# A change to a kernel

A Trainium2 kernel in raw Bass. Each change is traced through the code before it is run; then its result is given, and at the end why.

## The inputs

From the reference program:

~~~python
D_MODEL = 1024
BATCH = 1
SEQ = 512
DEPTH = 2
ATT_HEADS = 8
ATT_KV_GROUPS = 2
ATT_HPG = ATT_HEADS // ATT_KV_GROUPS
HEAD_DIM = 64
D_ATT = ATT_HEADS * HEAD_DIM
D_KV = ATT_KV_GROUPS * HEAD_DIM
N_BRANCH = 3
CMP_LEN = 32
CMP_STRIDE = 16
CMP_HIDDEN = 256
SLC_BLOCK = 64
SLC_TOPN = 16
WINDOW = 512
Q_BLOCK = 128
SEL_FORCE = 1.0e4
REL_BUCKETS = 32
REL_MAX_DIST = 128
GMLP_GROUPS = 4
GMLP_GROUP_DIM = 64
D_GMLP = GMLP_GROUPS * GMLP_GROUP_DIM
GMLP_CHUNK = 128
SSM_HEADS = 4
SSM_HEAD_DIM = 64
D_SSM = SSM_HEADS * SSM_HEAD_DIM
SSM_GROUPS = 2
SSM_STATE = 128
SSM_CONV = 4
SSM_CHUNK = 256
D_XBC = D_SSM + 2 * SSM_GROUPS * SSM_STATE
D_MIX = D_ATT + D_GMLP + D_SSM
D_ATT_IN = D_ATT + 6 * D_KV + ATT_HEADS * N_BRANCH
D_GMLP_IN = 2 * D_GMLP
D_SSM_IN = D_SSM + D_XBC + SSM_HEADS
D_IN = D_ATT_IN + D_GMLP_IN + D_SSM_IN
D_FF = 2816
N_SUB = 3
ALPHA = (2 * DEPTH) ** 0.25
BETA = (8 * DEPTH) ** -0.25
LN_EPS = 1e-5
_first_inputs = first_inputs
ROT_DIM = HEAD_DIM // 4
def setup_inputs(seed=0):
    out = dict(first_inputs(seed))
    for name, value in second_inputs(seed + 1).items():
        if name != "x":
            out[name + "_2"] = value
    return out
def setup_inputs(seed=0):
    import zlib
    import numpy as np
    out = dict(_drawn_inputs(seed))
    spreads = {}
    factors = {'norm_g_2': 7.638,
     'fox_q_norm_2': 8.0,
     'fox_k_norm_2': 8.0,
     'dsw_q_norm_2': 8.0,
     'dsw_k_norm_2': 8.0}
    for name, (base, spread) in spreads.items():
        noise = np.random.default_rng([zlib.crc32(name.encode()), seed]).standard_normal(out[name].shape)
        drawn = base * np.exp(spread * noise) if base else spread * noise
        out[name] = __import__('jax').numpy.asarray(drawn.astype(out[name].dtype))
    for name, factor in factors.items():
        out[name] = (out[name] * factor).astype(out[name].dtype)
    return out
~~~

## The kernel

This version passes the check below. Parts that the changes do not touch are left out, as marked.

~~~python
from contextlib import ExitStack
import numpy as np
import concourse.bass as bass
from concourse import mybir
F32 = mybir.dt.float32
F32R = mybir.dt.float32r
I32 = mybir.dt.int32
ALU = mybir.AluOpType
ACT = mybir.ActivationFunctionType
AX = mybir.AxisListType
P = 128
T = 512
TT = T // P
D = 1024
KD = D // P
# ... lines 16 to 22 left out
HD = 64
QSCALE = -(HD ** -0.5)
BIG = 1.0e30
NCMP = 31
CMPW = 64
TOEP = 896
REV = 1024
DIST0 = 511
PAIRS = 8
GROUPS = 3
ZRING = 12
DSW_GROUP0 = LAYERS * 4 * 6 + PAIRS * 2
RAW_SLOTS = 4
# ... lines 36 to 64 left out
        self.before = before
# ... lines 66 to 73 left out
        self.acc = 0
# ... lines 75 to 78 left out
    def add(self, kind, **f):
        n = self.bump(kind)
        s = Step(kind, n, dict(self.count), **f)
        self.steps.append(s)
        return s
# ... lines 84 to 99 left out
def make_plan():
    p = Plan()
    later = []
    filler = []
    owed = []
    def after(k, fn, acc=None):
        later.append([k, fn, acc])
        if acc is not None:
            fill(owed.pop() if owed else 0)
    def fresh(n=1):
        held = [e for e in later if e[2] is not None and e[2] <= p.acc + n - 1 - ACC_BANKS]
        while held:
            later.remove(held[0])
# ... lines 113 to 126 stand in the diff
            later.remove(e)
            e[1]()
    def gemm(src, act, acc, kc=KD, k0=0, start=True, stop=True, reads=None, lead=None, per=0):
        s = p.unit("gemm", src, kc * P, src=src[0], act=act, acc=acc, kc=kc, k0=k0, start=start, stop=stop,
                   reads=reads, lead=lead, batch=None, upto=kc)
        if lead == 2:
# ... lines 133 to 135 left out
        if per and lead is None:
            cut = 1 if per > 4 else 2
# ... lines 138 to 142 left out
        if lead in (0, 1):
# ... lines 144 to 156 left out
    def narrow(src, acc, nc_):
        s = p.unit("gemm", src, KD * nc_, src=src[0], act="h", acc=acc, kc=KD, k0=0, start=True, stop=True,
                   reads=None, lead="narrow", batch=None, nc=nc_)
# ... lines 160 to 167 left out
        for _ in range(min(k, len(p.pending))):
# ... lines 169 to 185 left out
    def project_out(act, srcs, deps, gate, stats):
        last = None
        for d in range(KD):
            a = p.new_acc()
            for j, (src, kc, k0) in enumerate(srcs(d)):
                gemm(src, act, a, kc=kc, k0=k0, start=j == 0, stop=j == len(srcs(d)) - 1,
                     reads=deps(j) if d == 0 else None)
# ... lines 193 to 196 left out
            last = s
        if stats:
            p.add("stat", d=last["d"], r=last.n, src="resid", center=gate is not None)
    def ffn(f, hn, m):
# ... lines 201 to 207 left out
        for t in range(KF):
            if t > 1:
                tiles.append((p.new_acc(), p.new_acc()))
            if t != 1:
                gemm(("ffn13", (f, t, 0)), "h", tiles[t][0], reads=hn if t == 0 else None, lead=0 if t == 0 else None)
            gemm(("ffn13", (f, t, 1)), "h", tiles[t][1], lead=1 if t == 0 else None)
            if t == 0:
                tiles.append((p.new_acc(), p.new_acc()))
                gemm(("ffn13", (f, 1, 0)), "h", tiles[1][0], lead=2)
            gate(t)
            ada(2 if t < 3 else 1)
        ada(24)
# ... lines 220 to 244 stand in the diff
        gcount[0] += 1
        z = (g - DSW_GROUP0 if evac["fam"] == "dsw" else g) % ZRING
        return [dict(j, group=g, z=z, slot=i, evac=dict(evac, g=g, z=z)) for i, j in enumerate(js)]
    def mixout(tile, dst, scale=None, pair=None, src="heads", t=0):
        a = fresh()
        s = p.add("mixout", tile=tile, dst=dst, scale=scale, pair=pair, acc=a, src=src, t=t,
                  hin=p.bump("mixout_hi") if pair is None else None)
        p.read(a, s)
        return s
# ... lines 254 to 259 left out
    hn = norm(False, ("mod", 0), None, stats=False)
    for l in range(LAYERS):
        queue_mod(3 * l + 1)
        ffn(2 * l, hn, 3 * l)
        hn = norm(True, ("mod", 3 * l + 1), 3 * l)
        queue_mod(3 * l + 2)
        def proj(c, lead=None, per=0):
# ... lines 267 to 275 left out
        for f, _ in posts:
# ... lines 277 to 286 left out
        for j in range(2):
            a0, a1 = fresh(2), fresh()
            for q in range(4):
                p.unit("cmp", ("cmp1", (l, j, q)), 1024, split=False, l=l, j=j, q=q, a0=a0, a1=a1)
            s = p.add("cmph", l=l, j=j, a0=a0, a1=a1)
            p.read(a0, s)
            p.read(a1, s)
            a = fresh()
# ... lines 295 to 308 stand in the diff
        drain()
        for hp in range(4):
            mixout(hp, "h")
        p.add("gln", l=l)
        a = [fresh() for _ in range(2)]
# ... lines 314 to 316 left out
        for t in range(2):
            mixout(4 + t, "h", src="gmlp", t=t)
# ... lines 319 to 344 left out
        hn = norm(True, ("mod", 3 * l + 2), 3 * l + 1)
        queue_mod(3 * l + 3)
        ffn(2 * l + 1, hn, 3 * l + 2)
        if l == 0:
            hn = norm(True, ("mod", 3), 2)
        else:
            norm(True, None, 5)
            for d in range(KD):
                p.add("sqx", d=d)
                if d:
# ... lines 355 to 362 stand in the diff
            while squared:
                squared[0]()
            b = flip(a, 0)
            p.add("qkn", acc=b)
            def scale():
                if scale not in squared:
                    return
                squared.remove(scale)
                n = p.add("qks", acc=b, rot=rot, rn=None if rot is None else p.bump("rotated"))
                p.read(b, n)
                if held in later:
# ... lines 374 to 396 stand in the diff
        p.read(a, s)
        fill(owed.pop() if owed else 0)
    def fox_jobs(hp):
        def bias(hh):
# ... lines 401 to 418 stand in the diff
            narrow(("foxf", ()), a, 16)
            a2 = fresh()
# ... lines 421 to 428 stand in the diff
    mo = p.count["mixout"]
    project_out("mix", lambda d: [(("foxo", (d,)), KD, 0)], lambda j: mo - 1,
                gate=None, stats=True)
    hn = norm(False, ("rms", 1), None)
    hd = hn
    p.add("rot")
    def unperm(g, hp, k):
        a, a2 = fresh(2), fresh()
        s = p.add("unperm", dg=g, acc=a, acc2=a2)
        p.read(a, s, 0)
        p.read(a2, s, 1)
    def dsw_jobs(hp, g):
        js = []
# ... lines 442 to 462 stand in the diff
    mo = p.count["blend"]
    project_out("mix", lambda d: [(("dswo", (d,)), KD, 0)], lambda j: mo - 1,
                gate=None, stats=False)
    p.add("finish")
    return p
# ... lines 468 to 472 left out
def program(nc, A, out):
    plan = make_plan()
    units = plan.units
    with ExitStack() as ctx:
# ... lines 477 to 492 left out
        st = sb("st", [P, 8])
# ... lines 494 to 498 left out
        def col(name, i=0, n=1):
# ... lines 500 to 508 left out
        with ExitStack() as one:
# ... lines 510 to 518 left out
            with ExitStack() as two:
# ... lines 520 to 530 left out
                toep = p1("toep_bias", [P, 2, 2, TOEP])
# ... lines 532 to 551 left out
            with ExitStack() as two:
                def p2(name, shape, dt=F32):
                    return two.enter_context(nc.sbuf_tensor(name, shape, dt))
                act_hi["mix"] = p2("mix_hi", [P, KD, T], F32R)
                act_lo["mix"] = p2("mix_lo", [P, KD, T], F32R)
                o3 = p2("o3", [P, GROUPS, TT, P])
# ... lines 558 to 564 stand in the diff
                ss2 = p2("ss2", [P, 8])
                var = p2("var", [P, 8])
                rt = [p2(f"rt{i}", [P, TT, 2, 8]) for i in range(4)]
                fl = p2("fl", [P, TT, 16])
                fl2 = p2("fl2", [P, TT, 16])
                lnz = p2("lnz", [P, 2 * GROUPS, TT])
                lse = p2("lse", [P, 2 * GROUPS, TT])
                rep = p2("rep", [P, TT, P])
                og = p2("og", [P, GROUPS, T])
                lg = p2("lg", [P, GROUPS, T])
                fb = lg[:, 0:2, :]
                crow = og[0:16, 0, :]
                wsum = p2("wsum", [P, T])
# ... lines 578 to 588 left out
        rev_d = nc.dram_tensor("rev_scratch", (8, P, REV), F32)
# ... lines 590 to 595 left out
        def acc(a):
            return acc_bank[a % ACC_BANKS]
# ... lines 598 to 602 left out
        s_toep = [sem(f"toep{i}") for i in range(2)]
# ... lines 604 to 636 left out
        s_qkt_out = sem("qkt_out")
# ... lines 638 to 679 left out
        s_s_ready = sem("s_ready")
        s_scores_mm = sem("scores_mm")
        s_sgate_out = sem("sgate_out")
# ... lines 683 to 701 left out
        s_values_mm = sem("values_mm")
# ... lines 703 to 712 left out
            def link(ins):
                count[0] += 1
                ins.then_inc(s_chain, 1)
                eng.wait_ge(s_chain, count[0])
# ... lines 717 to 725 left out
            return perm_tiles(q2[b:b + HD, s["set"], :], s["dg"])[:, s["i"]]
# ... lines 727 to 738 left out
            return perm_tiles(k2[b:b + HD, s["set"], :], s["dg"])[:, i]
# ... lines 740 to 746 left out
        def job_bias(s):
            i, n = s["i"], job_len(s)
            if s["fam"] == "nsa":
                t = toep[:, (s["h"] // 2) % 2, s["h"] % 2, :]
                if s["br"] == 0:
                    at = 415 - i * P
# ... lines 753 to 775 left out
        def _(sp):
# ... lines 777 to 782 left out
            for src, width, split, u, kind, n in units:
                slot = u % RAW_SLOTS
                if u >= RAW_SLOTS:
                    _, _, s0, _, k0, n0 = units[u - RAW_SLOTS]
# ... lines 787 to 796 left out
                sp.dma_start(raw[slot][:, 0:width], ap).then_inc(s_raw[slot], 16)
# ... lines 798 to 813 left out
        def _(pool):
# ... lines 815 to 826 left out
            for s in plan.steps:
                if s.kind in ("gemm", "ada", "cmp"):
                    while low_at <= ahead[s["u"]]:
                        w_low(low_at)
                        low_at += 1
                elif s.kind == "norm" and s["h"] is not None:
                    h_low(s)
# ... lines 834 to 840 stand in the diff
                while hi_at[0] <= k:
                    j = hi_at[0]
                    u, width = splits[j]
                    loaded(act, u)
                    if j >= SPLIT_SLOTS:
                        act.wait_ge(s_gemm_mm, j - SPLIT_SLOTS + 1)
                    A_(w_hi[j % SPLIT_SLOTS][:, 0:width], raw[u % RAW_SLOTS][:, 0:width], ACT.Copy).then_inc(s_w_hi, 1)
                    hi_at[0] += 1
            def start(s):
                A_(csil[:, :], col("c", 0, KD), ACT.Silu).then_inc(s_csil, 1)
# ... lines 851 to 854 left out
            def load_toep(l, hp):
                act.wait_ge(s_rev_dma, 16)
                for hh in range(2):
                    src = bass.AP(rev_d, (2 * hp + hh) * P * REV + P - 1, [[REV - 1, P], [1, TOEP]])
                    act.dma_start(toep[:, hp % 2, hh, :], src).then_inc(s_toep[hp % 2], 16)
            def unit(s):
                w_high_up_to(ahead[s["u"]])
            def gate(s):
# ... lines 863 to 866 left out
                A_(tmp_a[n % 2][:, :], acc(s["a1"])[:, :], ACT.Silu).then_inc(s_gate_silu, 1)
            def resid(s):
                n, d = s.n, s["d"]
                act.wait_ge(s_gemm_mm, plan.last_gemm[s["acc"]] + 1)
                if s["gate"] is not None:
# ... lines 872 to 875 left out
                    A_(tmp_a[n % 2][:, :], acc(s["acc"])[:, :], ACT.Identity,
                           scale=mod[:, m, 16 + d:17 + d]).then_inc(s_resid_y, 1)
# ... lines 878 to 881 left out
            def square(s, d):
# ... lines 883 to 887 left out
                A_(tmp_b[j % 2][:, :], x[:, d, :], ACT.Square).then_inc(s_square, 1)
# ... lines 889 to 892 left out
            def norm(s):
                hx = s["h"]
                if s["stats"]:
                    act.wait_ge(s_norm_var, s["sn"] + 1)
                    A_(st2[:, 0:4], st2[:, 4:8], ACT.Sqrt,
                           bias=col("eps5") if s["center"] else col("eps6")).then_inc(s_norm_std, 1)
                if hx is not None:
                    for d in range(KD):
# ... lines 901 to 905 left out
                        if hx[0] == "mod":
# ... lines 907 to 909 left out
                            A_(tmp_h[d % 2][:, :], x[:, d, :], ACT.Identity,
                                   scale=modg[:, m, d:d + 1], bias=modg[:, m, 8 + d:9 + d]).then_inc(s_h_act, 1)
                        else:
                            A_(tmp_h[d % 2][:, :], tmp_a[d % 2][:, :], ACT.Identity,
                                   scale=col("norm2", hx[1] * KD + d)).then_inc(s_h_act, 1)
                if s["x"] is not None:
                    for d in range(KD):
                        if hx is None:
                            act.wait_ge(s_norm_t, s["sn"] * KD + d + 1)
                        else:
                            act.wait_ge(s_h_act, s["hn"] * KD + d + 1)
                        A_(x[:, d, :], x[:, d, :], ACT.Identity, scale=col("ln_g", s["x"] * KD + d),
                               bias=col("ln_b", s["x"] * KD + d)).then_inc(s_norm_x, 1)
            def gd(s):
# ... lines 924 to 926 left out
                act.wait_ge(s_gd_x, s.n + 1)
                link(A_(gates[:, :, :], ps[:, :, 0:24], ACT.Sigmoid))
                link(A_(dtmp2[:, :, :], dtmp[:, :, :], ACT.Abs))
                link(A_(dtmp2[:, :, :], dtmp2[:, :, :], ACT.Exp, scale=-1.0))
                link(A_(dtmp2[:, :, :], dtmp2[:, :, :], ACT.Ln, bias=1.0))
# ... lines 932 to 937 stand in the diff
                if not proj_on_act(c):
                    return
                if s["flat"]:
                    act.wait_ge(s_flip_mm, plan.flipped[s["acc"]] + 1)
                else:
                    act.wait_ge(s_gemm_mm, plan.last_gemm[s["acc"]] + 1)
                if c < 4:
                    A_(q1[:, c, :], ps[:, :], ACT.Copy, scale=QSCALE).then_inc(s_proj_act, 1)
                elif c < 16:
                    dst = (ug, vg, zg)[(c - 10) // 2][:, :, (c % 2) * P:(c % 2 + 1) * P]
                    src = ps[:, :].rearrange("p (t c) -> p t c", t=TT)
                    A_(dst, src, ACT.Silu if c >= 14 else ACT.Gelu_apprx_tanh).then_inc(s_proj_act, 1)
                else:
# ... lines 951 to 953 left out
                    A_(xpad[:, 3:T + 3], ps[:, :], ACT.Copy).then_inc(s_proj_act, 1)
                    act.wait_ge(s_conv, k + 1)
                    A_(xbc[:, c - 16, :], xbc[:, c - 16, :], ACT.Silu,
                           bias=col("conv_b", l * 6 + c - 16)).then_inc(s_xbc, 1)
            def cmph(s):
                act.wait_ge(s_cmph_b, s.n + 1)
                if s.n >= 1:
                    act.wait_ge(s_cmpo_mm, s.n)
# ... lines 962 to 968 stand in the diff
                act.wait_ge(s_gemm_mm, plan.last_gemm[s["acc"]] + 1)
                act.wait_ge(s_stat_mm, s.before["stat"])
                if n >= 2:
                    act.wait_ge(s_flip_mm, n - 1)
                A_(tmp_f[n % 2][:, :], acc(s["acc"])[:, :], ACT.Copy).then_inc(s_flip_copy, 1)
            def softmax(s):
                j, L = s.n, job_len(s)
                g, i = s["z"], s["slot"]
                act.wait_ge(s_s_ready, j + 1)
                if j >= 3:
                    act.wait_ge(s_turn_mm, j - 2)
                if s["slot"] == 0 and s["group"] >= 4:
                    act.wait_ge(s_heads_done, s["group"] - 3)
                A_(pT[j % 3][:, 0:L], sT[j % 2][:, 0:L], ACT.Exp, scale=-1.0,
                       bias=mn[:, g, i:i + 1], accum_out=zs[:, g, i:i + 1]).then_inc(s_p_ready, 1)
            def copy_pt(s):
# ... lines 985 to 987 left out
                if j >= 2:
                    act.wait_ge(s_values_mm, j - 1)
                A_(ptT[j % 2][0:K, 0:nb * P], pt_bank[0:K, 0:nb * P], ACT.Copy).then_inc(s_pt_copied, 1)
            def lse_(s):
                z = s["z"]
                act.wait_ge(s_heads_done, s.before["heads"])
                A_(lnz[:, :, :], zs[:, z:z + 2 * GROUPS, :], ACT.Ln).then_inc(s_lse_ln, 1)
            def mixout(s):
                n, t, dst = s.n, s["tile"], s["dst"]
                act.wait_ge(s_mixout_mm, n + 1)
                if s["pair"] is not None:
                    return
                sc = col(*s["scale"]) if s["scale"] else col("one")
                A_(act_hi[dst][:, t, :], acc(s["acc"])[:, :], ACT.Identity, scale=sc).then_inc(s_mixout_hi, 1)
            def sss_exp(s):
# ... lines 1003 to 1012 left out
                if i == TT - 1:
                    A_(E[:, 0:P], diag, ACT.Exp, bias=csc[:, i, h:h + 1]).then_inc(s_sss_e, 1)
                else:
                    link(A_(E[:, 0:P], diag, ACT.Exp, bias=csc[:, i, h:h + 1]))
                    A_(E[:, P:(TT - i) * P], ps[:, (i + 1) * P:T], ACT.Exp, bias=csc[:, i, h:h + 1]).then_inc(s_sss_e, 1)
            def xtok_(s):
                n, t = s.n, s["t"]
                act.wait_ge(s_xtok_mm, n + 1)
                A_(xtok[:, :, t * P:(t + 1) * P], acc(s["acc"])[:, :].rearrange("p (t c) -> p t c", t=TT),
                       ACT.Copy).then_inc(s_xtok_copy, 1)
            def ssn(s):
                act.wait_ge(s_ssg_out, 2 * s.n + 1 + 1)
                A_(tmp_a[0][:, :].rearrange("p (t c) -> p t c", t=TT), opair[:, :, :], ACT.Square).then_inc(s_ssn_sq, 1)
                act.wait_ge(s_ssn_sum, s.n + 1)
                A_(gstd[:, :], mv[:, :, 0], ACT.Sqrt, scale=1.0 / P, bias=col("eps5")).then_inc(s_ssn_std, 1)
            def gln(s):
                act.wait_ge(s_scores_mm, s.before["scores"])
                act.dma_start(gw, A["gws"][s["l"]]).then_inc(s_gw_dma, 16)
                act.wait_ge(s_gln_mv, s.n + 1)
                A_(gstd[:, :], mv[:, :, 1], ACT.Sqrt, bias=col("eps5")).then_inc(s_gln_std, 1)
            def fgate(s):
                act.wait_ge(s_fgate_x, 1)
                link(A_(fl2[:, :, :], fl[:, :, :], ACT.Abs))
                link(A_(fl2[:, :, :], fl2[:, :, :], ACT.Exp, scale=-1.0))
                A_(fl2[:, :, :], fl2[:, :, :], ACT.Ln, bias=1.0).then_inc(s_fgate_ln, 1)
            def fbias(s):
# ... lines 1039 to 1045 stand in the diff
                act.wait_ge(s_flip_mm, plan.flipped[s["acc"]] + 1)
                A_(tmp_a[0][:, :], acc(s["acc"])[:, :], ACT.Square).then_inc(s_qkn_sq, 1)
            def qks(s):
                act.wait_ge(s_qkn_ss, s.n + 1)
                link(A_(ss2[:, :], ss[:, :], ACT.Ln, scale=1.0 / HD, bias=col("eps6")))
                A_(ss2[:, :], ss2[:, :], ACT.Exp, scale=-0.5).then_inc(s_qkn_std, 1)
# ... lines 1052 to 1066 stand in the diff
                act.wait_ge(s_gemm_mm, plan.last_gemm[s["acc"]] + 1)
# ... lines 1068 to 1074 stand in the diff
                if n >= GROUPS:
                    act.wait_ge(s_blend_out, n // GROUPS)
                a, b = acc(s["acc"]), acc(s["acc2"])
                A_(perm_tiles(og[:, g, :], g), perm_tiles(a[:, :], 0), ACT.Copy).then_inc(s_unperm_o, 1)
                act.wait_ge(s_unperm_mm, 2 * n + 1 + 1)
                A_(perm_tiles(lg[:, g, :], g), perm_tiles(b[:, :], 0), ACT.Copy).then_inc(s_unperm_l, 1)
            def rot(s):
# ... lines 1082 to 1084 left out
                link(A_(an2[:, :, :], ang[:, :, :], ACT.Abs))
                A_(cs8[:, 0, :, :], an2[:, :, :], ACT.Sin, scale=-1.0, bias=col("halfpi")).then_inc(s_rot_cs, 1)
            def blend(s):
                n = s.n
                act.wait_ge(s_blend_sub, n + 1)
                for g in range(GROUPS):
                    ins = A_(lg[:, g, :], lg[:, g, :], ACT.Exp)
                    link(ins) if g < GROUPS - 1 else ins.then_inc(s_blend_exp, 1)
            parts = dict(start=start, gemm=unit, ada=unit, cmp=unit, gate=gate, resid=resid, sqx=sqx, norm=norm, gd=gd, proj=proj,
                         cmph=cmph, toep=toep_step, soft=softmax, turn=copy_pt, lse=lse_, mixout=mixout, rev=rev, flip=flip, qkt=qkt,
                         sss=sss_exp, xtok=xtok_, ssn=ssn, gln=gln, fgate=fgate, fbias=fbias, qkn=qkn, qks=qks,
                         vcopy=vcopy, sgate=sgate, unperm=unperm, rot=rot, blend=blend)
# ... lines 1097 to 1100 left out
        def _(dve):
# ... lines 1102 to 1152 left out
                    V.tensor_tensor(x[:, d, :], x[:, d, :], acc(s["acc"])[:, :], ALU.add).then_inc(s_resid_z, 1)
            def norm(s):
                if s["stats"]:
                    dve.wait_ge(s_stat_mm, s.before["stat"])
                    if s["center"]:
                        link(V.tensor_scalar(st[:, 0:8], o_bank[:, 0:8], STAT_N, None, ALU.mult))
                        link(V.tensor_tensor(st2[:, 4:8], st[:, 0:4], st[:, 0:4], ALU.mult))
                        V.tensor_tensor(st2[:, 4:8], st[:, 4:8], st2[:, 4:8], ALU.subtract).then_inc(s_norm_var, 1)
# ... lines 1161 to 1163 left out
                    V.reciprocal(st[:, 4:8], st2[:, 0:4]).then_inc(s_norm_r, 1)
                    dve.wait_ge(s_norm_bc, s["sn"] + 1)
                for d in range(KD):
                    if s["stats"]:
# ... lines 1168 to 1170 left out
                        else:
                            if d >= 2:
                                dve.wait_ge(s_h_act, s["hn"] * KD + d - 1)
# ... lines 1174 to 1199 left out
            def proj(s):
# ... lines 1201 to 1219 left out
                if c in (4, 5):
                    j = c - 4
                    for g in range(2):
                        for l2 in range(2):
                            for half in range(2):
                                src = ps[g * HD:(g + 1) * HD, half * 16:half * 16 + NCMP * 16]
                                src = src.rearrange("p (n j l) -> p j n l", j=8, l=2)[:, :, :, l2]
# ... lines 1227 to 1256 left out
                    V.tensor_copy(kc[:, :, :], acc(s["acc"])[:, 0:62].rearrange("p (g n) -> p g n", g=2)).then_inc(s_cmpo_out, 1)
                else:
                    V.tensor_copy(vc[:, :, :], acc(s["acc"])[0:NCMP, 0:128].rearrange("p (g n) -> p g n", g=2)).then_inc(s_cmpo_out, 1)
            def scores(s):
                j, L = s.n, job_len(s)
                g, i = s["z"], s["slot"]
                dve.wait_ge(s_scores_mm, j + 1)
                if j >= 2:
                    dve.wait_ge(s_p_ready, j - 1)
                if s["fam"] == "nsa" and s["br"] == 0 and s["slot"] == 0 and s["h"] % 2 == 0:
                    hp = s["h"] // 2
                    dve.wait_ge(s_toep[hp % 2], 32 * (2 * s["l"] + hp // 2 + 1))
                if s["fam"] == "fox" and s["slot"] == 0:
                    dve.wait_ge(s_fbias_out, 2 * s["pair"] + s["hh"] + 1)
                if s["slot"] == 0 and s["group"] >= 4:
                    dve.wait_ge(s_heads_done, s["group"] - 3)
                V.tensor_tensor_reduce(sT[j % 2][:, 0:L], s_bank[j % 2][:, 0:L], job_bias(s), 1.0, 3.0e38,
                                           ALU.add, ALU.min, mn[:, g, i:i + 1]).then_inc(s_s_ready, 1)
            def heads(s):
                dve.wait_ge(s_values_mm, s["j"] + 1)
                out_ = head_bank[s["g"] % 2][:, 0:256].rearrange("p (t c) -> p t c", t=TT)
                link(V.reciprocal(rz[:, 0:4], zs[:, s["z"], :]))
                if s["fam"] == "nsa":
# ... lines 1280 to 1285 left out
                    if br == 0:
                        V.tensor_tensor(o, out_, w, ALU.mult).then_inc(s_heads_done, 1)
# ... lines 1288 to 1294 left out
                if s["fam"] == "fox":
                    if s["hh"] == 0:
                        dve.wait_ge(s_mixout_mm, s.before["mixout"])
                    o = o3[:, 0, :, b:b + HD]
                else:
                    if s["hh"] == 0 and s.before.get("unperm", 0):
                        dve.wait_ge(s_unperm_mm, 2 * s.before["unperm"])
                    o = o3[:, s["dg"], :, b:b + HD]
                V.tensor_tensor(o, out_, w, ALU.mult).then_inc(s_heads_done, 1)
                dve.wait_ge(s_heads_done, s.n + 1)
            def lse_(s):
                dve.wait_ge(s_lse_ln, s.n + 1)
                link(V.tensor_tensor(lse[:, :, :], mn[:, s["z"]:s["z"] + 2 * GROUPS, :], lnz[:, :, :], ALU.subtract))
            def unperm(s):
                g = s["dg"]
                if s.n >= 1:
                    dve.wait_ge(s_unperm_mm, 2 * s.n)
                V.tensor_copy(rep[:, :, :].rearrange("p t (h c) -> p t h c", h=2),
                              lse[:, 2 * g:2 * g + 2, :].rearrange("p h t -> p t h").unsqueeze(3)
                              .to_broadcast([P, TT, 2, HD])).then_inc(s_unperm_rep, 1)
            def mixout(s):
                n, t, dst = s.n, s["tile"], s["dst"]
                hi, lo = act_hi[dst][:, t, :], act_lo[dst][:, t, :]
# ... lines 1318 to 1324 stand in the diff
                dve.wait_ge(s_mixout_hi, s["hin"] + 1)
                sc = col(*s["scale"]) if s["scale"] else col("one")
                V.scalar_tensor_tensor(out=lo, in0=acc(s["acc"])[:, :], scalar=sc, in1=hi.bitcast(F32),
                                           op0=ALU.mult, op1=ALU.subtract).then_inc(s_mixout_lo, 1)
            def gln(s):
# ... lines 1330 to 1361 left out
                V.tensor_tensor_scan(csr, ones, acc(s["acc"])[0:4, :], 0.0, ALU.mult, ALU.add).then_inc(s_cs_scan, 1)
# ... lines 1363 to 1372 left out
            def ssb(s):
                n = s.n
                dve.wait_ge(s_ssb_mm, n + 1)
                if n % 4 == 0:
                    dve.wait_ge(s_values_mm, s.before["values"])
# ... lines 1378 to 1389 left out
                V.tensor_tensor(pT[k % 2][:, 0:L], sT[k % 2][:, 0:L], acc(s["acc"])[:, 0:L], ALU.mult).then_inc(s_sss_mul, 1)
            def ssg(s):
                n, h, hh = s.n, s["h"], s["hh"]
                dve.wait_ge(s_ssy_mm, 4 * n + 3 + 1)
                if hh == 0:
                    dve.wait_ge(s_mixout_mm, s.before.get("mixout", 0))
# ... lines 1396 to 1413 left out
                V.tensor_tensor(fl[:, :, :], acc(s["acc"])[:, 0:64].rearrange("p (t c) -> p t c", t=TT), b,
                                    ALU.add).then_inc(s_fgate_x, 1)
# ... lines 1416 to 1455 left out
            def rot(s):
# ... lines 1457 to 1476 left out
            def blend(s):
                n, t = s.n, s["tile"]
                dve.wait_ge(s_unperm_l, GROUPS * n + GROUPS)
                link(V.tensor_tensor(wsum[:, :], lg[:, 0, :], lg[:, 1, :], ALU.min))
                link(V.tensor_tensor(wsum[:, :], wsum[:, :], lg[:, 2, :], ALU.min))
                for g in range(GROUPS):
                    ins = V.tensor_tensor(lg[:, g, :], wsum[:, :], lg[:, g, :], ALU.subtract)
                    link(ins) if g < GROUPS - 1 else ins.then_inc(s_blend_sub, 1)
                dve.wait_ge(s_blend_exp, n + 1)
                for g in range(GROUPS):
                    link(V.tensor_tensor(og[:, g, :], og[:, g, :], lg[:, g, :], ALU.mult))
                link(V.tensor_tensor(wsum[:, :], lg[:, 0, :], lg[:, 1, :], ALU.add))
                link(V.tensor_tensor(wsum[:, :], wsum[:, :], lg[:, 2, :], ALU.add))
                link(V.reciprocal(wsum[:, :], wsum[:, :]))
                link(V.tensor_tensor(og[:, 0, :], og[:, 0, :], og[:, 1, :], ALU.add))
# ... lines 1492 to 1498 stand in the diff
            parts = dict(start=start, mod=mod_, gate=gate, resid=resid, norm=norm, gd=gd, proj=proj, cmph=cmph,
                         cmpo=cmpo, scores=scores, heads=heads, rev=rev, lse=lse_, unperm=unperm, mixout=mixout, gln=gln, gsp=gsp, cs=cs, xtok=xtok_,
                         ssb=ssb, sss=sss, ssg=ssg, ssn=ssn, fgate=fgate, qkn=qkn, qks=qks, rot=rot, blend=blend)
            for s in plan.steps:
# ... lines 1503 to 1505 left out
        def _(pe):
            mm = nc.tensor.matmul
            pe.wait_ge(s_const, 16 * n_const)
            def bank_free(a):
# ... lines 1510 to 1560 left out
                elif kind == "sgate":
                    pe.wait_ge(s_sgate_out, n + 1)
# ... lines 1563 to 1581 left out
            def ada(s):
                u, m, c = s["u"], s["m"], s["c"]
                loaded(pe, u)
                if c == 0:
# ... lines 1586 to 1588 left out
                    if s.before.get("heads", 0):
                        pe.wait_ge(s_heads_done, s.before["heads"])
                    if s.before.get("ssg", 0):
                        pe.wait_ge(s_ssg_out, s.before["ssg"])
                at = (m % 2) * 24 + c
# ... lines 1594 to 1604 left out
            def gemm(s):
# ... lines 1606 to 1610 left out
                if s["lead"] == 2:
# ... lines 1612 to 1614 left out
                    for k in range(KD):
                        pe.wait_ge(s_h_lo, s["batch"][0]["reads"] * KD + k + 1)
# ... lines 1617 to 1622 left out
                if s["reads"] is not None:
                    if s["act"] == "gu":
                        pe.wait_ge(s_gate_lo, s["reads"] + 1)
                    elif s["src"] == "dswo":
                        pe.wait_ge(s_blend_out, s["reads"] + 1)
                    else:
                        pe.wait_ge(s_mixout_lo, s["reads"] + 1)
# ... lines 1630 to 1655 left out
                tiles = perm_tiles(tmp_f[n % 2][:, :], s["perm"])
                turn_tiles(acc(s["acc2"]), [tiles[:, i] for i in range(TT)]).then_inc(s_flip_mm, 1)
            def stat(s):
# ... lines 1659 to 1662 left out
                if d == 0:
                    if s.before.get("heads", 0):
                        pe.wait_ge(s_heads_done, s.before["heads"])
                    if s.before.get("ssg", 0):
                        pe.wait_ge(s_ssg_out, s.before["ssg"])
                    if s.before.get("norm_stats", 0) > 0:
                        pe.wait_ge(s_norm_var, s.before.get("norm_stats", 0))
                for half, src in enumerate((x[:, d, :], tmp_b[j % 2][:, :])):
                    if half == 0 and not s["center"]:
                        continue
                    for i in range(TT):
                        first = d == 0 and i == 0 and (half == 0 or not s["center"])
# ... lines 1675 to 1677 left out
            def norm(s):
# ... lines 1679 to 1681 left out
                if s.before.get("scores", 0):
                    pe.wait_ge(s_s_ready, s.before["scores"])
# ... lines 1684 to 1720 left out
            def scores(s):
                j, L = s.n, job_len(s)
                if j >= 2:
                    pe.wait_ge(s_s_ready, j - 1)
                if s["slot"] == 0:
# ... lines 1726 to 1729 left out
                    else:
                        pe.wait_ge(s_qkt_out, s.before["qkt"])
# ... lines 1732 to 1736 left out
                ins.then_inc(s_scores_mm, 1)
            def turn(s):
                j, L = s.n, job_len(s)
                pe.wait_ge(s_p_ready, j + 1)
                if j >= 1:
                    pe.wait_ge(s_pt_copied, j)
                for b in range((L + P - 1) // P):
                    w = min(P, L - b * P)
                    ins = nc.tensor.transpose(pt_bank[0:w, b * P:(b + 1) * P], pT[j % 3][:, b * P:b * P + w], ident)
                ins.then_inc(s_turn_mm, 1)
            def values(s):
# ... lines 1748 to 1750 left out
                if s["slot"] == 0:
                    if s["group"] >= 2:
                        pe.wait_ge(s_heads_done, s["group"] - 1)
# ... lines 1754 to 1756 left out
                    if s["fam"] != "nsa":
                        pe.wait_ge(s_vcopy_out, s.before["vcopy"])
# ... lines 1759 to 1761 left out
                ins.then_inc(s_values_mm, 1)
            def mixout(s):
                a = s["acc"]
                if s["src"] == "heads":
                    pe.wait_ge(s_heads_done, s.before["heads"])
                elif s["src"] == "gmlp":
                    pe.wait_ge(s_gsp_out, 2 * s.before["gsp"])
                else:
                    pe.wait_ge(s_ssn_out, s.before["ssn"])
                bank_free(a)
                if s["src"] == "gmlp":
                    srcs = [gm[:, i, s["t"] * P:(s["t"] + 1) * P] for i in range(TT)]
                else:
                    srcs = [opair[:, i, :] for i in range(TT)]
                    if s["src"] == "heads":
                        t = s["tile"]
                        srcs = [o3[:, 0, i, :] if s["pair"] is not None else otok[:, i, t * P:(t + 1) * P]
                                for i in range(TT)]
                turn_tiles(acc(a), srcs).then_inc(s_mixout_mm, 1)
# ... lines 1781 to 1806 left out
            def ssb(s):
                h, n = s["h"], s.n
                if n % 4 == 0:
                    pe.wait_ge(s_s_ready, s.before["scores"])
# ... lines 1811 to 1819 left out
            def ssy(s):
# ... lines 1821 to 1823 left out
                if i == 0:
# ... lines 1825 to 1827 left out
                    pe.wait_ge(s_heads_done, s.before["heads"])
# ... lines 1829 to 1843 left out
            def qkt(s):
                pe.wait_ge(s_qkn_qn, s["q"] + 1)
                if s["rot"] is not None:
                    pe.wait_ge(s_qkn_rot, s["rn"] + 1)
                bank_free(s["acc"])
                turn_tiles(acc(s["acc"]), [qn[s["q"] % 2][:, i, :] for i in range(TT)]).then_inc(s_qkt_mm, 1)
            def unperm(s):
                pe.wait_ge(s_heads_done, s.before["heads"])
                pe.wait_ge(s_unperm_rep, s.n + 1)
                for a, src in ((s["acc"], o3[:, s["dg"], :, :]), (s["acc2"], rep)):
                    bank_free(a)
                    turn_tiles(acc(a), [src[:, i, :] for i in range(TT)]).then_inc(s_unperm_mm, 1)
            parts = dict(start=start, ada=ada, gemm=gemm, part=part, stat=stat, norm=norm, cmp=cmp_, cmpo=cmpo, scores=scores,
                         turn=turn, values=values, mixout=mixout, gsp=gsp, cs=cs, xtok=xtok_, ssb=ssb, sss=sss,
# ... lines 1858 to 1871 left out
def _layout(v):
# ... lines 1873 to 1879 left out
    at = 0
# ... lines 1881 to 1893 left out
    o["fox"] = _tiles(fw[:, :4 * D])
    o["foxf"] = _narrow(fw[:, 4 * D:])
    o["foxo"] = _tiles(f["fox_w_out_2"][0])
    o["dsw"] = _tiles(f["dsw_w_in_2"][0])
# ... lines 1898 to 1958 left out
~~~

## The check

Each version is built for the chip and then run in the instruction-level simulator with its race detector on. The run must end, and the outputs must be finite and agree with the reference within bounds. A version can fail by a data race, a semaphore race, a deadlock, NaN or inf, wrong values, a read of memory that it has not written, or a refusal by the build. The simulator fills memory that was never written with NaN and refuses most reads of bytes that still belong to an earlier tile.

## Change 1, to the kernel above

~~~diff
--- before.py
+++ after.py
@@ -113,14 +113,60 @@
             held[0][1]()
             held = [e for e in later if e[2] is not None and e[2] <= p.acc + n - 1 - ACC_BANKS]
         return p.new_acc()
+    queue, at, base, due_now, squared, age = [], [0], [0], [], [], [0]
+    def turn():
+        i, n = at[0], len(queue)
+        at[0] += 1
+        if i < n:
+            before, f, _, _ = queue[i]
+            for b in before:
+                b()
+            p.add("scores", **f)
+        if base[0] <= i - 1 < n:
+            p.add("soft", **queue[i - 1][1])
+        if base[0] <= i - 2 < n:
+            p.add("turn", **queue[i - 2][1])
+        if base[0] <= i - 3 < n:
+            _, f, last, behind = queue[i - 3]
+            p.add("values", **f)
+            if last:
+                p.add("heads", j=i - 3, **f["evac"])
+            due_now.extend(behind)
+        age[0] += 1
     def fill(k, within=False):
         n = 0
-        while n < k and filler and not (within and filler[0][1]):
-            filler.pop(0)[0]()
+        while n < k:
+            if squared and age[0] > 1:
+                squared[0]()
+            elif due_now:
+                if within and due_now[0][1]:
+                    break
+                due_now.pop(0)[0]()
+            elif at[0] < len(queue):
+                if within and queue[at[0]][0]:
+                    break
+                turn()
+            else:
+                break
             n += 1
         return n
+    def force(scored, valued):
+        while at[0] < scored or at[0] - 3 < valued:
+            if at[0] == len(queue):
+                drain()
+                return
+            settle()
+            turn()
+        settle()
+    def settle():
+        while due_now:
+            due_now.pop(0)[0]()
     def drain():
-        fill(len(filler))
+        settle()
+        while base[0] < len(queue) and at[0] < len(queue) + 3:
+            turn()
+            settle()
+        at[0] = base[0] = len(queue)
     def flush():
         while later:
             e = min(later, key=lambda e: e[2] is None)
@@ -220,25 +266,11 @@
         at = [sum(DOWN[:j]) for j in range(len(DOWN) + 1)]
         project_out("gu", lambda d: [((f"ffn2_{j}", (f, d)), DOWN[j], at[j]) for j in range(len(DOWN))],
                     lambda j: g0 + at[j + 1] - 1, gate=(m, 0.5), stats=True)
-    def jobs(js):
-        n = len(js)
-        first = [None]
-        def turn(i):
-            if i < n:
-                s = p.add("scores", **js[i])
-                if i == 0:
-                    first[0] = s.n
-            if 0 <= i - 1 < n:
-                p.add("soft", **js[i - 1])
-            if 0 <= i - 2 < n:
-                p.add("turn", **js[i - 2])
-            if 0 <= i - 3 < n:
-                p.add("values", **js[i - 3])
-                g = js[i - 3]["group"]
-                if i - 3 == n - 1 or js[i - 2]["group"] != g:
-                    p.add("heads", j=first[0] + i - 3, **js[i - 3]["evac"])
-        for i in range(n + 3):
-            filler.append((lambda i=i: turn(i), False))
+    def jobs(js, before=(), behind=()):
+        for i, f in enumerate(js):
+            last = i == len(js) - 1
+            queue.append((list(before) if i == 0 else [], f,
+                          last or js[i + 1]["group"] != f["group"], list(behind) if last else []))
     gcount = [0]
     def group(js, evac):
         g = gcount[0]
@@ -295,14 +327,12 @@
             s = p.add("cmpo", l=l, j=j, acc=a)
             p.read(a, s)
         for hp in range(4):
-            if hp < 3:
-                filler.append((lambda hp=hp: p.add("toep", l=l, hp=hp + 1), False))
             js = []
             for hh in range(2):
                 for br in range(3):
                     js += group([dict(fam="nsa", l=l, h=2 * hp + hh, br=br, i=i) for i in range(TT)],
                                 dict(fam="nsa", h=2 * hp + hh, br=br, l=l))
-            jobs(js)
+            jobs(js, behind=[(lambda hp=hp: p.add("toep", l=l, hp=hp + 2), False)] if hp < 2 else [])
         for c in range(10, 22):
             after(1, *proj(c, per=9))
         flush()
@@ -355,8 +385,10 @@
                     p.add("stat", d=d - 1, r=d - 1, src="sqx", center=False)
             p.add("stat", d=KD - 1, r=KD - 1, src="sqx", center=False)
     hn = norm(False, ("rms", 0), None)
-    squared = []
-    def qk(src, which, col, rot, reads=None, lead=None, per=0):
+    start2, ends = len(queue), []
+    def owners(st):
+        return ends[st - 2] if st >= 2 else start2
+    def qk(src, st, which, col, rot, reads=None, lead=None, per=0):
         a = fresh()
         gemm(src, "h", a, reads=reads, lead=lead, per=per)
         def normed():
@@ -374,23 +406,27 @@
                     later.remove(held)
                 after(1, lambda: back(n))
             def back(n):
+                force(owners(st), 0)
                 b = fresh()
-                s = p.add("qkt", acc=b, which=which, col=col, q=n.n, rot=rot, rn=n["rn"])
+                s = p.add("qkt", acc=b, which=(which, st % 2), used=owners(st), col=col, q=n.n, rot=rot, rn=n["rn"])
                 p.read(b, s)
             held = [1, scale, b]
             squared.append(scale)
+            age[0] = 0
             later.append(held)
-            filler.insert(1, (scale, False))
         after(1, normed, a)
-    def vproj(src, slot, perm, lead=None, per=0):
+    def vproj(src, st, perm, lead=None, per=0):
         a = fresh()
         gemm(src, "h", a, lead=lead, per=per)
         def post():
+            force(0, owners(st))
             b = flip(a, perm)
-            s = p.add("vcopy", slot=slot, acc=b)
+            s = p.add("vcopy", slot=st % 2, acc=b, used=owners(st))
             p.read(b, s)
         after(1, post, a)
-    def gproj(src, per=0):
+    def gproj(src, st, per=0):
+        if st >= 0:
+            force(0, ends[st])
         a = fresh()
         gemm(src, "h", a, per=per)
         s = p.add("sgate", acc=a)
@@ -401,18 +437,17 @@
             a = fresh()
             s = p.add("fbias", h=2 * hp + hh, hh=hh, acc=a)
             p.read(a, s)
-        js = []
         for hh in range(2):
-            filler.append((lambda hh=hh: bias(hh), True))
-            js += group([dict(fam="fox", hh=hh, i=i, pair=hp, set=hp % 2) for i in range(TT)],
+            js = group([dict(fam="fox", hh=hh, i=i, pair=hp, set=hp % 2) for i in range(TT)],
                         dict(fam="fox", hh=hh, pair=hp))
-        jobs(js)
-        filler.append((lambda: mixout(hp, "mix", pair=hp), True))
+            jobs(js, before=[lambda hh=hh: bias(hh)],
+                 behind=[(lambda: mixout(hp, "mix", pair=hp), True)] if hh == 1 else [])
+        ends.append(len(queue))
     for hp in range(PAIRS):
         lead = hp == 0
-        qk(("fox", (hp,)), ("q", hp % 2), ("fox_qk", 0), None, hn if lead else None, 0 if lead else None, per=4)
-        qk(("fox", (8 + hp,)), ("k", hp % 2), ("fox_qk", 1), None, None, 1 if lead else None, per=4)
-        vproj(("fox", (16 + hp,)), hp % 2, 0, 2 if lead else None, per=4)
+        qk(("fox", (hp,)), hp, "q", ("fox_qk", 0), None, hn if lead else None, 0 if lead else None, per=4)
+        qk(("fox", (8 + hp,)), hp, "k", ("fox_qk", 1), None, None, 1 if lead else None, per=4)
+        vproj(("fox", (16 + hp,)), hp, 0, 2 if lead else None, per=4)
         if lead:
             flush()
             a = fresh()
@@ -421,8 +456,7 @@
             s = p.add("fgate", acc=a, acc2=a2)
             p.read(a, s, 0)
             p.read(a2, s, 1)
-        drain()
-        gproj(("fox", (24 + hp,)))
+        gproj(("fox", (24 + hp,)), hp - 2, per=4)
         after(1, lambda hp=hp: fox_jobs(hp))
     flush()
     drain()
@@ -442,21 +476,23 @@
         for hh in range(2):
             js += group([dict(fam="dsw", dg=g, hh=hh, i=i, pair=hp, set=(GROUPS * hp + g) % 2) for i in range(TT)],
                         dict(fam="dsw", dg=g, hh=hh, pair=hp))
-        jobs(js)
+        behind = []
         if g == GROUPS - 1:
-            filler.append((lambda: p.add("lse", z=js[0]["z"] - 4), False))
+            behind.append((lambda: p.add("lse", z=js[0]["z"] - 4), False))
             for k in range(GROUPS):
-                filler.append((lambda k=k: unperm(k, hp, k), True))
-            filler.append((lambda: p.add("blend", tile=hp), False))
+                behind.append((lambda k=k: unperm(k, hp, k), True))
+            behind.append((lambda: p.add("blend", tile=hp), False))
+        jobs(js, behind=behind)
+        ends.append(len(queue))
     for hp in range(PAIRS):
         for g in range(GROUPS):
-            st_ = (GROUPS * hp + g) % 2
+            st_ = PAIRS + GROUPS * hp + g
             lead = hp == 0 and g == 0
-            qk(("dsw", (g * 8 + hp,)), ("q", st_), ("dsw_qk", g), g, hn if lead else None, 0 if lead else None, per=5)
-            qk(("dsw", (24 + g * 8 + hp,)), ("k", st_), ("dsw_qk", 3 + g), 3 + g, None, 1 if lead else None, per=5)
+            qk(("dsw", (g * 8 + hp,)), st_, "q", ("dsw_qk", g), g, hn if lead else None, 0 if lead else None, per=4)
+            qk(("dsw", (24 + g * 8 + hp,)), st_, "k", ("dsw_qk", 3 + g), 3 + g, None, 1 if lead else None, per=4)
             if g == GROUPS - 1:
-                gproj(("dsw", (72 + hp,)), per=5)
-            vproj(("dsw", (48 + g * 8 + hp,)), st_, g, 2 if lead else None, per=5)
+                gproj(("dsw", (72 + hp,)), PAIRS + GROUPS * hp - 4 if hp >= 2 else -1, per=4)
+            vproj(("dsw", (48 + g * 8 + hp,)), st_, g, 2 if lead else None, per=4)
             after(1, lambda hp=hp, g=g: dsw_jobs(hp, g))
     flush()
     drain()
@@ -558,7 +594,7 @@
                 q2 = p2("q2", [P, 2, T])
                 k2 = p2("k2", [P, 2, T])
                 v2 = p2("v2", [P, 2, TT, P])
-                sg = p2("sg", [P, T])
+                sg = [p2(f"sg{i}", [P, T]) for i in range(2)]
                 qn = [p2(f"qn{i}", [P, TT, P]) for i in range(2)]
                 rq = p2("rq", [P, 8])
                 ss = p2("ss", [P, 8])
@@ -834,7 +870,15 @@
         @block.scalar
         def _(act):
             link = chain_of(act, s_act_chain)
-            A_ = nc.scalar.activation
+            tables = [None]
+            def A_(out_, in_, func, **k):
+                if func in (ACT.Exp, ACT.Ln):
+                    if tables[0] != "exp":
+                        nc.scalar.preload_act_table_set("natural_log_exp_and_others")
+                    tables[0] = "exp"
+                elif func not in (ACT.Copy, ACT.Identity, ACT.Square, ACT.Abs):
+                    tables[0] = None
+                return nc.scalar.activation(out_, in_, func, **k)
             act.wait_ge(s_const, 16 * n_const)
             hi_at = [0]
             def w_high_up_to(k):
@@ -932,6 +976,7 @@
                 A_(row("a_log", 4 * l, 4), row("a_log", 4 * l, 4), ACT.Exp).then_inc(s_gd_ln, 1)
                 act.dma_start(cw2[:, :, :], A["cmp2"][l]).then_inc(s_small_dma, 16)
                 load_toep(l, 0)
+                load_toep(l, 1)
             def proj(s):
                 l, c = s["l"], s["c"]
                 ps = acc(s["acc"])
@@ -962,7 +1007,7 @@
                 link(A_(hid[:, 0, :], acc(s["a0"])[:, 0:62], ACT.Gelu_apprx_tanh, bias=b1c[:, 0:1]))
                 A_(hid[:, 1, :], acc(s["a1"])[:, 0:62], ACT.Gelu_apprx_tanh, bias=b1c[:, 1:2]).then_inc(s_cmph_act, 1)
             def toep_step(s):
-                act.wait_ge(s_s_ready, s.before.get("scores", 0))
+                act.wait_ge(s_s_ready, s.before["values"])
                 load_toep(s["l"], s["hp"])
             def flip(s):
                 n = s.n
@@ -1039,7 +1084,7 @@
                 n = s.n
                 act.wait_ge(s_fbias_mm, n + 1)
                 if n >= 2:
-                    act.wait_ge(s_s_ready, s.before.get("scores", 0))
+                    act.wait_ge(s_s_ready, s.before["scores"] - TT)
                 A_(fb[:, s["hh"], :], acc(s["acc"])[:, :], ACT.Copy).then_inc(s_fbias_out, 1)
             def qkn(s):
                 n = s.n
@@ -1052,15 +1097,13 @@
             def qkt(s):
                 which, g = s["which"]
                 act.wait_ge(s_qkt_mm, s.n + 1)
-                if s.before.get("scores", 0):
-                    act.wait_ge(s_scores_mm, s.before["scores"])
+                act.wait_ge(s_scores_mm, s["used"])
                 sc = col(*s["col"])
                 dst = (q2 if which == "q" else k2)[:, g, :]
                 A_(dst, acc(s["acc"])[:, :], ACT.Identity, scale=sc).then_inc(s_qkt_out, 1)
             def vcopy(s):
                 act.wait_ge(s_flip_mm, plan.flipped[s["acc"]] + 1)
-                if s.before.get("scores", 0):
-                    act.wait_ge(s_values_mm, s.before.get("scores", 0))
+                act.wait_ge(s_values_mm, s["used"])
                 A_(v2[:, s["slot"], :, :], acc(s["acc"])[:, :].rearrange("p (t c) -> p t c", t=TT),
                        ACT.Copy).then_inc(s_vcopy_out, 1)
             def sgate(s):
@@ -1068,7 +1111,7 @@
                 act.wait_ge(s_mixout_lo, s.before["mixout"])
                 if s.before.get("blend", 0):
                     act.wait_ge(s_blend_out, s.before["blend"])
-                A_(sg[:, :], acc(s["acc"])[:, :], ACT.Silu).then_inc(s_sgate_out, 1)
+                A_(sg[s.n % 2][:, :], acc(s["acc"])[:, :], ACT.Silu).then_inc(s_sgate_out, 1)
             def unperm(s):
                 n, g = s.n, s["dg"]
                 act.wait_ge(s_unperm_mm, 2 * n + 1)
@@ -1318,7 +1361,7 @@
                 dve.wait_ge(s_mixout_mm, n + 1)
                 if s["pair"] is not None:
                     dve.wait_ge(s_sgate_out, s["pair"] + 1)
-                    link(V.tensor_tensor(wsum[:, :], acc(s["acc"])[:, :], sg[:, :], ALU.mult))
+                    link(V.tensor_tensor(wsum[:, :], acc(s["acc"])[:, :], sg[s["pair"] % 2][:, :], ALU.mult))
                     link(V.tensor_copy(hi, wsum[:, :]))
                     V.tensor_tensor(lo, wsum[:, :], hi.bitcast(F32), ALU.subtract).then_inc(s_mixout_lo, 1)
                     return
@@ -1492,7 +1535,7 @@
                 link(V.tensor_tensor(og[:, 0, :], og[:, 0, :], og[:, 2, :], ALU.add))
                 link(V.tensor_tensor(og[:, 0, :], og[:, 0, :], wsum[:, :], ALU.mult))
                 dve.wait_ge(s_sgate_out, PAIRS + n + 1)
-                link(V.tensor_tensor(og[:, 0, :], og[:, 0, :], sg[:, :], ALU.mult))
+                link(V.tensor_tensor(og[:, 0, :], og[:, 0, :], sg[(PAIRS + n) % 2][:, :], ALU.mult))
                 hi, lo = act_hi["mix"][:, t, :], act_lo["mix"][:, t, :]
                 link(V.tensor_copy(hi, og[:, 0, :]))
                 V.tensor_tensor(lo, og[:, 0, :], hi.bitcast(F32), ALU.subtract).then_inc(s_blend_out, 1)
~~~

### Trace

1. The hunks in order.
   - The plan gets one global `queue` with `at`, `base`, `due_now`, `squared` and `age`, and new `turn`, `fill`, `force`, `settle` and `drain`.
   - `jobs` appends to `queue`, and `heads` takes `j=i - 3`.
   - NSA: toep for `hp + 2` goes in `behind`.
   - `qk`, `vproj` and `gproj` take `st` and `force`, and the first two `used`. `filler.insert(1, (scale, False))` goes.
   - Fox: bias becomes `before`, mixout `behind`, the per-pair drain goes, and `gproj` gets `per=4`.
   - DSW: `lse`, `unperm` and `blend` go in `behind`, and `per` becomes 4.
   - `sg` becomes two tiles.
   - `A_` preloads an activation table set.
   - `gd` also loads toep slot 1.
   - The waits of toep, fbias, qkt and vcopy change.
   - The readers and writer of `sg` index by parity.

2. Numbering. All score jobs pass through `queue` in order, so queue index equals score number. `heads` with `j=i - 3` waits `s_values_mm >= j+1`, as before. After `drain`, `at = base = len(queue)`, and `base[0] <= i - 1` stops finished jobs from being emitted twice. This holds.

3. Toep. Layer 0 loads slots 0 and 1 in `gd`, giving each `s_toep` 32. Heads 0 and 1 of hp 0, and hp 1, wait for 32; hp 2 and 3 wait for 64. Could the hp 2 load overwrite slot 0 too soon? It is emitted after the last values of hp 0 and waits `s_s_ready >= s.before["values"]`, the count of jobs through hp 0. At turn i that needs score i-3, which needs soft i-5, already emitted on ACT. At layer 1 ACT has run every layer 0 soft, each behind `s_s_ready`. The question closes there.

4. Fbias. `fb[:, hh]` is last read by the previous pair's scores for the same hh. For pair 1, hh 0, 8 fox scores precede and `- TT` asks for the first 4, the readers of `fb[:, 0]`. For hh 1, 12 precede and 8 are asked for, which covers `fb[:, 1]`. Both windows are exact. ACT is not blocked on itself: the wait needs soft i-7 at most.

5. `sg`. Sgate hp writes slot hp % 2, last read by mixout hp-2. `force(0, ends[st])` with st = hp-2 emits those values, and `settle` emits the mixout before the sgate step, so `s_mixout_lo >= before["mixout"]` covers it. In DSW at hp = 2 the index is 8+6-4 = 10, pair 0's last group, whose `settle` emits blend 0. Sgate 8 and 9 follow all fox mixouts. `s_sgate_out` needs no change.

6. Reuse of `q2`, `k2` and `v2`. `owners(st) = ends[st-2]`: st 10 uses `ends[8]`, appended by the first `dsw_jobs`. Parity of 8+3hp+g equals the jobs' `set`. `s_scores_mm` and `s_values_mm` at these counts cover the old readers, and `force` emits them first. Overwriting too early is excluded.

7. The opposite direction: are `q2` and `k2` written before the new scores? PE waits at slot 0 for `s_qkt_out >= s.before["qkt"]`, which counts only qkt steps already in the plan. So `back` of k must be planned before the scores of its set. In fox, normed(k) runs after the v gemm at the latest. The gproj gemm then runs the held scale at the latest, `back` joins `later`, and only afterwards does `after(1, lambda hp=hp: fox_jobs(hp))` join, so `back` comes first. For hp 0 `flush()` does it. Fox holds.

8. DSW lacks that spare gemm where `g` is 0 or 1. For st 8 the order is q, k, v, then `after(1, ... dsw_jobs)`. After the v gemm, normed(k8) puts `held = [1, scale, b]` in `later` and scale in `squared`, with `age[0] = 0`. Then post(v8) and dsw_jobs(0, 0) join. Formerly `filler.insert(1, ...)` on a filler without jobs put scale near the front, so the next fill ran it. Now fill runs it only if `squared and age[0] > 1`, and `age` rises only in `turn`.

9. Is there any turn to raise it? Before DSW comes `drain()`, so `at == len(queue)`; no DSW job is queued yet and `due_now` is empty. Every fill in the q gemm of st 9 reaches `else: break`. Scale k8 therefore waits for the held entry at the end of that gemm, or for a `fresh` in that pass. It then does `after(1, lambda: back(n))`, which lands behind dsw_jobs(0, 0). Dsw_jobs falls due in that pass and enqueues 8 jobs; `back` with count 1 waits for the next gemm. The ticking lines in `gemm` are left out; this reading follows the count given to `after`.

10. The next gemm, k of st 9, has `per=4`. Its fill finds `squared` empty and `queue[at[0]][0]` empty, so `turn()` emits scores for set 0 while `back(k8)` is still unplanned. The counted `before["qkt"]` includes q8 but not k8, so PE passes with `k2[:, 0, :]` holding the k of fox pair 6. Four turns cover slots 0 to 3 of head 0; any owed fills take head 1 too.

11. Does this show as a race? `back(k8)` afterwards puts its transposes behind those scores on PE, and the Trainium skill's TensorE page states that matmuls complete in program order. ACT writes `k2` only after `s_qkt_mm`, so that write follows the stale reads. A slot 0 score after it waits for `s_qkt_out`. A group split around `back` would leave later slots with no such wait, but four or eight turns end on a group boundary. Stale k2 is written memory and finite.

12. Same pattern later: if only one job is left when normed(k) resets `age`, the fill makes one turn and stops with `age` at 1. Starvation can recur in the DSW loop.

13. Remaining places. Table preload: Copy, Identity, Square and Abs leave `tables` alone; the skill's ScalarE page says cheap functions are in every set and names the set holding exp and ln. `sg` adds 2 KiB per partition; the total cannot be formed. Nested turns through `fresh` inside a bias need a pending `post` that is three banks old; pacing makes this unlikely.

14. Weighing: the late k of the first DSW set is met on every schedule, because the plan is static, provided the hidden ticking behaves as its counts say. It yields finite scores from a stale key tile, which points to wrong values. A race from a split group ranks second.

Verdict before the run: it gives wrong values (chance of passing: 40 in 100).

### Result

The version failed with a data race.

~~~text
RaceCondition: Single-core race (core 0)
WRITE(k2) without proper synchronization with prior op READ(k2) which is PE instruction #12911, but this WRITE is only synchronized with PE instructions through #12910.
Prior Instruction I-31317 :  PE Matmult wait:S[s_ready]>=262 out=[dt.float32@sps1_set:[[512, 128], [1, 256]]] in=[dt.float32@k2_set+65792:[[1024, 64], [1, 256]], dt.float32@q2_set+65920:[[1024, 64], [1, 128]]] start_tensor_calc=True stop_tensor_calc=True tile_size=(64, 128) tile_position=(64, 0)  update:S[scores_mm]++1
Current Instruction I-7009 : ACT Activation wait:S[scores_mm]>=248 out=[dt.float32@k2_set:[[1024, 128], [1, 512]]] in=[dt.float32@acc0_set:[[512, 128], [1, 512]], 0, dt.float32@cols_set+405:[[421, 128], [1, 1]], 0] func=ActivationFunctionType.Identity  update:S[qkt_out]++1
~~~

## Why change 1 failed

Another version passed the same check. Against the failing version:

~~~diff
--- before.py
+++ after.py
@@ -388,7 +388,15 @@
     start2, ends = len(queue), []
     def owners(st):
         return ends[st - 2] if st >= 2 else start2
+    backs = []
+    def complete(st):
+        while squared:
+            squared[0]()
+        for e in [e for t, e in backs if t == st and e in later]:
+            later.remove(e)
+            e[1]()
     def qk(src, st, which, col, rot, reads=None, lead=None, per=0):
+        force(owners(st), 0)
         a = fresh()
         gemm(src, "h", a, reads=reads, lead=lead, per=per)
         def normed():
@@ -405,8 +413,8 @@
                 if held in later:
                     later.remove(held)
                 after(1, lambda: back(n))
+                backs.append((st, later[-1]))
             def back(n):
-                force(owners(st), 0)
                 b = fresh()
                 s = p.add("qkt", acc=b, which=(which, st % 2), used=owners(st), col=col, q=n.n, rot=rot, rn=n["rn"])
                 p.read(b, s)
@@ -416,10 +424,10 @@
             later.append(held)
         after(1, normed, a)
     def vproj(src, st, perm, lead=None, per=0):
+        force(0, owners(st))
         a = fresh()
         gemm(src, "h", a, lead=lead, per=per)
         def post():
-            force(0, owners(st))
             b = flip(a, perm)
             s = p.add("vcopy", slot=st % 2, acc=b, used=owners(st))
             p.read(b, s)
@@ -433,6 +441,7 @@
         p.read(a, s)
         fill(owed.pop() if owed else 0)
     def fox_jobs(hp):
+        complete(hp)
         def bias(hh):
             a = fresh()
             s = p.add("fbias", h=2 * hp + hh, hh=hh, acc=a)
@@ -472,6 +481,7 @@
         p.read(a, s, 0)
         p.read(a2, s, 1)
     def dsw_jobs(hp, g):
+        complete(PAIRS + GROUPS * hp + g)
         js = []
         for hh in range(2):
             js += group([dict(fam="dsw", dg=g, hh=hh, i=i, pair=hp, set=(GROUPS * hp + g) % 2) for i in range(TT)],
@@ -493,7 +503,7 @@
             if g == GROUPS - 1:
                 gproj(("dsw", (72 + hp,)), PAIRS + GROUPS * hp - 4 if hp >= 2 else -1, per=4)
             vproj(("dsw", (48 + g * 8 + hp,)), st_, g, 2 if lead else None, per=4)
-            after(1, lambda hp=hp, g=g: dsw_jobs(hp, g))
+            after(2, lambda hp=hp, g=g: dsw_jobs(hp, g))
     flush()
     drain()
     mo = p.count["blend"]
~~~

The message places both instructions. The printed loops give 192 NSA and 64 fox scores, so `wait:S[s_ready]>=262`, from `j - 1`, is score 263, counting from 0. That is the last job of the first DSW set: head 1, slot 3, which the partition-64 operands fit. The ACT write's 248 is `ends[6]`, the `used` of st 8, so it is that same set's own k.

`back` for k was planned after seven scores of its set had been emitted. The removed `filler.insert(1, (scale, False))` became `squared and age[0] > 1`, and `age` grows only in `turn`; after `drain()` nothing is queued, so the scale starves and `dsw_jobs` queues first. PE checks `s.before["qkt"]` only at slot 0, and that count lacked this k. The write waits for `s["used"]`, the old owners, and for its transposes, likely through #12910; score 263 follows as #12911, and nothing orders the two.

The rule comes from the code: a set's first score must be planned after both of its qkt steps. `complete(PAIRS + GROUPS * hp + g)`, using `backs`, runs the scale and `back` before the jobs are queued, which is a cure. `after(2, ...)` likely adds slack. A chip would be harmed: seven scores read the stale key tile, and the eighth races (not run).

The trace in hindsight. Steps 8 to 10 reached the late `back`, but step 11 dismissed the race with "four or eight turns end on a group boundary". That was assumed: the message puts seven scores before the write and one after. Printed lines warned of it: `fill` spends its count on scales and `due_now` as well as turns, and `back` runs between turns at any count. Only slot 0 has the `s_qkt_out` wait, so any other split is unordered, and the forecast should have been a data race.

Step 6's "Overwriting too early is excluded" holds only for old owners. The removed wait on all of `s.before["scores"]` had also covered this set's earlier planned scores, though not score 263, which is planned after the write. In the passing kernel the scale, inserted into an empty filler, ran at the next fill and likely put `back` ahead of the jobs.

Step 14 ranked the split second; it was what the check met. Step 12's later starvation is closed in the passing version by the same `complete` call in `dsw_jobs`.

To carry over. When a change replaces a wait on all earlier users with a wait on the old owners only, check that the refill is planned before every new reader. If only a group's first reader waits, check every point at which the plan can interleave the refill with that group.
